# A change to a kernel

A Trainium2 kernel in raw Bass. Each change is traced through the code before it is run; then its result is given, and at the end why.

## The inputs

From the reference program:

~~~python
D_MODEL = 1024
BATCH = 1
SEQ = 512
DEPTH = 1
GLA_HEADS = 4
GLA_DK = 128
GLA_DV = 256
GLA_GATE_RANK = 16
GLA_TAU = 16.0
GLA_CHUNK = 64
NSA_HEADS = 8
NSA_GROUPS = 2
NSA_REP = NSA_HEADS // NSA_GROUPS
NSA_DH = 64
NSA_CMP_LEN = 32
NSA_CMP_STRIDE = 16
NSA_SLC_LEN = 64
NSA_N_SEL = 16
NSA_WINDOW = 512
NSA_Q_BLOCK = 128
D_FF = 2816
RMS_EPS = 1e-6
NEG = -1e30
GLA_QK_W = GLA_HEADS * GLA_DK
GLA_V_W = GLA_HEADS * GLA_DV
NSA_Q_W = NSA_HEADS * NSA_DH
NSA_KV_W = NSA_GROUPS * NSA_DH
NSA_GATE_W = NSA_HEADS * 3
IN_SPLITS = (GLA_QK_W, GLA_QK_W, GLA_V_W, GLA_V_W, GLA_GATE_RANK,
             NSA_Q_W, NSA_KV_W, NSA_KV_W, NSA_KV_W, NSA_KV_W, NSA_KV_W, NSA_KV_W,
             NSA_GATE_W, D_MODEL, D_MODEL)
IN_WIDTH = 4 * GLA_QK_W // 2 + 2 * GLA_V_W + GLA_GATE_RANK + NSA_Q_W + 6 * NSA_KV_W + NSA_GATE_W + 2 * D_MODEL
CHUNK = 64
MIX_WIDTH = D_MODEL
CONV_A_WIDTH = D_MODEL // 4
CONV_A_K = 3
CONV_B_WIDTH = D_MODEL // 4
CONV_B_K = 31
SB_HEAD_DIM = 64
def setup_inputs(seed=0):
    out = dict(first_inputs(seed))
    for name, value in second_inputs(seed + 1).items():
        if name != "x":
            out[name + "_2"] = value
    return out
def setup_inputs(seed=0):
    import zlib
    import numpy as np
    out = dict(_drawn_inputs(seed))
    spreads = {}
    factors = {'nsa_cmp_pe_k': 8.0,
     'g_attn_2': 4.689,
     'b_conv_b_2': 64.0,
     'ln_b_g_2': 64.0,
     'ln_b_b_2': 64.0,
     'g_ffn_2': 24.55,
     'g_final_2': 8.075}
    for name, (base, spread) in spreads.items():
        noise = np.random.default_rng([zlib.crc32(name.encode()), seed]).standard_normal(out[name].shape)
        drawn = base * np.exp(spread * noise) if base else spread * noise
        out[name] = jnp.asarray(drawn.astype(out[name].dtype))
    for name, factor in factors.items():
        out[name] = (out[name] * factor).astype(out[name].dtype)
    return out
~~~

## The kernel

This version passes the check below. Parts that the changes do not touch are left out, as marked.

~~~python
from collections import defaultdict
from contextlib import ExitStack
import numpy as np
import concourse.bass as bass
from concourse import mybir
F32 = mybir.dt.float32
F32R = mybir.dt.float32r
U32 = mybir.dt.uint32
ALU = mybir.AluOpType
ACT = mybir.ActivationFunctionType
AXX = mybir.AxisListType.X
P = 128
S = 512
D = 1024
TT = S // P
KD = D // P
# ... lines 17 to 19 left out
GLA_H, DK, DV, RANK, TAU, CHUNK = 4, 128, 256, 16, 16.0, 64
NCH = S // CHUNK
NH, NG, DH = 8, 2, 64
REP = NH // NG
CL, CS = 32, 16
NCMP = (S - CL) // CS + 1
D_FF, D_FF2 = 2816, 4096
CW, KA, KB = 256, 3, 31
# ... lines 28 to 39 stand in the diff
OFF1 = dict(zip(_w, np.cumsum([0] + list(_w.values()))[:-1].tolist()))
_w2 = dict(ab=256, ac=256, ah=256, glu=512, q=512, k=512, v=512)
OFF2 = dict(zip(_w2, np.cumsum([0] + list(_w2.values()))[:-1].tolist()))
CH = 1024
# ... lines 44 to 55 left out
def catalogue():
    out = defaultdict(list)
    def by_column(layer, w, c, nk=KD):
        here = CH // nk
        for a in range(0, len(c), here):
            out[layer].append((layer, w, 0, nk, c[a:a + here]))
    def by_row(layer, w, c, row0, nk):
        here = CH // len(c)
# ... lines 64 to 101 left out
CHUNKS = []
# ... lines 103 to 113 left out
CON, NCON = {}, 0
for _name, _n in _con:
    CON[_name] = (NCON, _n)
# ... lines 117 to 130 left out
    key = np.arange(S)[None, :] - (S - P)
    put("dist", np.where(key <= p, key - p, NEG))
    t = p + P * np.arange(TT)[None, :]
    end = CS * np.arange(NCMP) + CL - 1
# ... lines 135 to 145 left out
READ_BY = dict(gv_out="A", qk_out="D", nv_out="A", cv_out="A", gr_out="AD", nk_out="A", nq_out="A",
               mg_out="A", mn_out="A", pg_out="D", pn_out="D", ow_out="D", gate_out="A", up_out="D", down1_out="D",
# ... lines 148 to 161 left out
class Kernel:
    def __init__(self, nc, T, wstream, vectors, consts, out, outer):
        self.nc, self.T, self.wstream, self.vectors, self.consts, self.out = nc, T, wstream, vectors, consts, out
        self.sem = {name: outer.enter_context(nc.semaphore(name)) for name in SEMAPHORES}
        self.banks = [outer.enter_context(nc.psum_tensor(f"bank{i}", [P, 512], F32)) for i in range(8)]
        self.tile_bank, self.core_bank = {}, {}
        self.tile_of, self.act_count, self.dve_count = {}, [], []
        self.place_all()
    def place(self, name, at, shape, dt=F32):
        size = 4
        for n in shape:
            size *= n
        at = -(-at // 32) * 32
        assert at + size <= self.nc.sbuf_usable_end, (name, at, size)
        self.end = at + size
        return self.nc.alloc_sbuf_tensor_at(name, [P] + shape, dt, offset=at)
    def place_all(self):
        place = self.place
        top = (self.nc.sbuf_usable_end - 16 * 1024) // 32 * 32
        base = self.nc.sbuf_base
        self.con = place("con", base, [NCON])
# ... lines 183 to 191 left out
        self.h_hi = place("h_hi", self.end, [KD, S], F32R)
        self.h_lo = place("h_lo", self.end, [KD, S], F32R)
# ... lines 194 to 202 left out
        self.v_gla = place("v_gla", self.end, [TT, GLA_H * DV])
        self.qkd = place("qkd", self.end, [2, 3, S])
        self.decay = place("decay", self.end, [2, NCH])
# ... lines 206 to 211 stand in the diff
        self.reset = place("reset", self.end, [S])
        self.gs = place("gs", self.end, [5, S])
        self.w1_k = place("w1_k", top, [CL, P])
        self.kc_t = place("kc_t", at, [32])
        self.v4 = place("v4", self.end, [NG, REP * DH])
# ... lines 217 to 227 stand in the diff
        self.on_lo = place("on_lo", self.end, [4, S], F32R)
        self.probs = place("probs", at, [2, REP, S])
        self.probs_t = place("probs_t", self.end, [3, S])
        self.sc = place("nsa_stats", self.end, [3, 40])
        assert self.end <= top - 16 * 1024
# ... lines 233 to 262 left out
    def halves_of(self, n):
        if n in GUESTS:
            return self.guest_hi[GUESTS[n][1]], self.guest_lo[GUESTS[n][1]]
        return self.w_hi[:, SLOT[n], :], self.w_lo[:, SLOT[n], :]
    def C(self, name):
        o, n = CON[name]
        return self.con[:, o:o + n]
# ... lines 270 to 275 left out
SB_UNIT_START = [sum(SB_UNIT_WIDTH[:n]) for n in range(len(SB_UNITS))]
# ... lines 277 to 280 left out
def unit_of(i, b, g):
    return (i * 2 + b) * NG + g
def rstd_index(stage, i, which=1):
# ... lines 284 to 286 left out
def finish(*steps):
    for s in steps:
        for _ in s:
            pass
class Order:
# ... lines 292 to 294 left out
        self.freed, self.h_from, self.last_up = {}, ("norm", 0), None
        self.cat_order, self.guests = [], set()
    def wait_ge(self, name, value):
        if self.covered.get(name, 0) < value:
            self.covered[name] = value
            self.queue.wait_ge(self.k.sem[name], value)
    def tile(self, *key):
        return self.k.tile_of[key]
    def by_act(self, *key):
        return self.k.act_count[self.k.tile_of[key]]
    def by_dve(self, *key):
        return self.k.dve_count[self.k.tile_of[key]]
    def bring(self, most):
        end = min(len(CHUNKS), self.split + most)
        while self.split < end:
            n = self.split
            if n in GUESTS:
                if GUESTS[n][0] not in self.guests:
                    return
            elif n in BEFORE and BEFORE[n] not in self.freed:
                return
            self.split += 1
            self.split_chunk(n, SIZES[n], self.freed.get(BEFORE.get(n)))
    def next_chunk(self, layer):
        n = self.used
        self.used += 1
        assert CHUNKS[n][0] == layer, (CHUNKS[n][0], layer)
        return n
    def by_column(self, layer, evacuate, n_tiles, src="h", nk=KD, width=P, f0=0):
# ... lines 324 to 440 left out
    def gla_phase(self):
# ... lines 442 to 444 left out
        def fills():
# ... lines 446 to 449 left out
        front = self.gla_front(0)
        for n, _ in enumerate(self.by_row("gla v", self.gv_out, KD, halves=(1,))):
# ... lines 452 to 454 left out
        for h in range(GLA_H):
            front = self.gla_front(h + 1) if h + 1 < GLA_H else iter(())
            if h == GLA_H - 1:
                self.load_w1_k()
            for n, _ in enumerate(self.gla_head(h)):
                next(rest if n in FILLS[h] else front, None)
            finish(front)
        finish(rest)
    def compression_phase(self):
        self.compression_begin()
# ... lines 465 to 534 stand in the diff
            self.og_split(f)
        for j in range(0, KD, 2):
            finish(self.by_column("merge gates", self.mn_out, 2, f0=j))
# ... lines 538 to 548 left out
    def up2(self, g, t0, nt):
        done = 0 if g else AHEAD
        yield from self.by_column("up 2", self.ff_out, nt - done, f0=t0 + done)
    def ffn(self, layer, groups, up, down_out):
        self.ffn_begin(layer)
        if layer == 1:
            first = [(self.up_out if j % 2 else self.gate_out, j // 2) for j in range(AHEAD)]
        else:
            first = [(self.ff_out, f) for f in range(AHEAD)]
# ... lines 558 to 591 left out
    def second_mixers(self):
# ... lines 593 to 619 left out
        for _ in rows:
# ... lines 621 to 623 left out
        for _ in range(4):
# ... lines 625 to 667 left out
        self.wide_linear()
        finish(split_cat())
        self.h_from = ("cat",)
# ... lines 671 to 677 stand in the diff
    key_turn = key_value = nsa_out = og_split = mixed_split = out_begin = ffn_begin = exp_ln_tables = nothing
    second_begin = conv_a_tap = conv_b_tap = norm_b_step = one_linear_bank = wide_linear = nothing
    sb_scores = sb_logs = sb_sums = sb_values = sb_out = cat_split = final_gain = end = nothing
    def gv_out(self, n, i, t): pass
    def qk_out(self, f, t): pass
# ... lines 683 to 687 left out
    def mg_out(self, f, t): pass
# ... lines 689 to 715 left out
class Listing(Order):
# ... lines 717 to 719 left out
    def next_chunk(self, layer):
        CHUNKS.append(self.layers[layer].pop(0))
        return len(CHUNKS) - 1
    def bring(self, most):
        pass
# ... lines 725 to 727 left out
SIZES = [nk * len(c) for _, _, _, nk, c in CHUNKS]
assert max(SIZES) <= CH
GUESTS = {n: (layer, m) for layer in ("up 1", "up 2")
          for m, n in enumerate([n for n, c in enumerate(CHUNKS) if c[0] == layer][:AHEAD])}
# ... lines 732 to 738 stand in the diff
        self.k.tile_of[key] = len(self.k.act_count)
        for letter, counts in (("A", self.k.act_count), ("D", self.k.dve_count)):
            before = max((c for c in counts if c), default=0)
            counts.append(before + 1 if letter in READ_BY[key[0]] else None)
    def column_tile(self, t, key, *_):
        self.count(key)
# ... lines 745 to 750 stand in the diff
    def load(self, name, to, source):
        self.nc.sync.dma_start(to, source).then_inc(self.k.sem[name], 16)
    def setup(self):
        k = self.k
        first = CON["eps"][0] + CON["eps"][1]
        self.load("got_ident", k.con[:, 0:first], k.consts[:, 0:first])
        self.load("x0_load0", k.x0[:, 0, :], self.x_rows()[:, 0, :])
        self.load("got_vec", k.vec[:, :], k.vectors)
        self.load("x0_load1", k.x0[:, 1, :], self.x_rows()[:, 1, :])
        self.first_load(0)
        self.first_load(1)
# ... lines 762 to 767 stand in the diff
        at = P * sum(SIZES[:n])
        source = self.k.wstream[at:at + P * SIZES[n]].rearrange("(p n) -> p n", p=P)
        self.load(f"raw_load{n % NRAW}", self.k.w_raw[:, n % NRAW, 0:SIZES[n]], source)
    def split_chunk(self, n, *_):
        if n + NRAW < len(CHUNKS):
            self.wait_ge("w_lo_pool" if ON_POOL[n] else "w_lo_dve", LO_COUNT[n])
# ... lines 774 to 794 stand in the diff
        self.wait_ge("mx_lo_dve", KD // 2)
        self.wait_ge("mx_lo_pool", KD // 2)
        self.load("load_x1", k.x1[:, :, :], self.x_rows())
        self.gain("norm_mix_post", k.T["norm_mix_post"][0])
# ... lines 799 to 820 left out
class TensorProgram(Order):
    def __init__(self, k, queue):
        super().__init__(k, queue)
        self.ends = [[] for _ in range(8)]
        self.rings = dict(linear=[[0, 1], -1], core=[[2, 3, 4, 5, 6, 7], -1], score=[[2, 3], -1], turns=[[4, 5], -1],
                          values=[[6, 7], -1])
    def take(self, ring, key, *ends):
        ring = self.rings[ring]
        ring[1] = (ring[1] + 1) % len(ring[0])
        b = ring[0][ring[1]]
        for name, value in self.ends[b]:
            self.wait_ge(name, value)
        self.ends[b] = list(ends)
        self.k.core_bank[key] = b
        return self.k.banks[b]
    def take_linear(self, t):
        k = self.k
        ends = [(name, counts[t]) for name, counts in (("lin_act", k.act_count), ("lin_dve", k.dve_count))
                if counts[t] is not None]
        bank = self.take("linear", ("tile", t), *ends)
        return bank
    def chunk_ready(self, n):
        self.wait_ge("w_lo_pool" if ON_POOL[n] else "w_lo_dve", LO_COUNT[n])
    def input_of(self, src):
# ... lines 845 to 851 left out
        _, _, _, g = src
        return k.f_hi[:, g % 2, :, :], k.f_lo[:, g % 2, :, :]
    def input_ready(self, src, j, i=TT - 1):
# ... lines 855 to 865 left out
        else:
            _, layer, t0, _ = src
            self.wait_ge("f_lo_made", (layer - 1) * (D_FF // P) + t0 + j + 1)
    def column_tile(self, t, key, n, w, nk, width, src):
        c = len(CHUNKS[n][4])
        hi, lo = (a[:, 0:nk * c].rearrange("p (k c) -> p k c", k=nk) for a in self.k.halves_of(n))
# ... lines 872 to 874 left out
        for j in range(nk):
# ... lines 876 to 879 left out
            done = self.nc.tensor.matmul(o, hi[:, j, cols], in_lo[:, j, :], start=False, stop=(j == nk - 1))
        done.then_inc(self.k.sem["lin_done"], 1)
    def column_half(self, key, n, half, stage):
# ... lines 883 to 885 left out
        hi, lo = (a[:, 0:KD * c].rearrange("p (k c) -> p k c", k=KD) for a in k.halves_of(n))
# ... lines 887 to 891 left out
        for j in range(KD):
            self.wait_ge("h_lo_made", KD * newest + j + 1)
            self.chunk_ready(n)
            self.nc.tensor.matmul(o, hi[:, j, :], k.h_hi[:, j, tokens], start=(j == 0), stop=False)
            self.nc.tensor.matmul(o, lo[:, j, :], k.h_hi[:, j, tokens], start=False, stop=False)
# ... lines 897 to 902 stand in the diff
        o = self.take_linear(t)[:, 0:c]
        rows = slice(P * i, P * i + P)
        for j in range(nk):
            n = held[j // CHUNKS[held[0]][3]]
            at = j % CHUNKS[held[0]][3] * c
            hi, lo = (a[:, at:at + c] for a in self.k.halves_of(n))
# ... lines 909 to 912 left out
            done = self.nc.tensor.matmul(o, in_hi[:, j, rows], lo, start=False, stop=(j == nk - 1))
        done.then_inc(self.k.sem["lin_done"], 1)
    def setup(self):
        self.wait_ge("got_ident", 16)
    def gla_begin(self):
        self.wait_ge("got_con", 16)
    def a_turn(self):
        k = self.k
        bank = self.take("core", "a", ("a_low_made", 1))
        self.wait_ge("lin_act", self.by_act("nv_out", 0, TT - 1))
# ... lines 923 to 939 left out
        bank = self.take("core", ("gate", h), ("gate_dve", 5 * h + 1))
# ... lines 941 to 947 left out
        bank = self.take("core", ("attn", h), ("attn_made", h + 1))
# ... lines 949 to 955 left out
        bank = self.take("core", ("kd", h), ("kd_rows_made", h + 1))
# ... lines 957 to 972 left out
        bank = self.take("core", ("o", h, j), ("o_normed", 2 * h + j + 1))
# ... lines 974 to 984 left out
    def gla_norm(self, h):
        k = self.k
        bank = self.take("core", ("o_sumsq", h), ("o_rs", 2 * h + 1))
        self.wait_ge("o_squared", 2 * h + 2)
# ... lines 989 to 1004 stand in the diff
        bank = self.take("core", ("cmp", x), ends)
        self.wait_ge("hid_made", 3 * x + 3)
# ... lines 1007 to 1014 left out
    def cmp_score(self, i):
        k = self.k
        self.wait_ge("kc_made", 1)
        self.wait_ge("lin_act", self.by_act("nq_out", REP - 1))
# ... lines 1019 to 1025 left out
    def cmp_turn(self, i):
        k = self.k
        self.o_banks = [self.take("values", ("nsa_o", i, g), ("on_lo_made", 2 * i + g + 1)) for g in range(NG)]
        bank = self.take("turns", ("pc", i), ("pc_t_made", i + 1))
        self.wait_ge("cmp_dve", 10 * i + 10)
        for g in range(NG):
            m = self.nc.tensor.transpose(bank[:, P * g:P * g + P],
                                         k.pc[:, REP * g:REP * (g + 1), :].rearrange("p h n -> p (h n)"), k.C("ident"))
        m.then_inc(k.sem["pc_turned"], 1)
    def cmp_value(self, i):
        k = self.k
        self.wait_ge("v4_made", REP)
        self.wait_ge("pc_t_made", i + 1)
        self.wait_ge("lin_act", self.by_act("nv_out", 0, TT - 1))
        for g in range(NG):
            for j in range(REP):
                m = self.nc.tensor.matmul(self.o_banks[g][0:DH, P * j:P * j + P], k.v4[:, g, DH * j:DH * j + DH],
                                          k.pc_t[:, g, :], start=(j == 0), stop=False, skip_group_check=True)
        m.then_inc(k.sem["cmp_o"], 1)
    def key_score(self, u, j):
# ... lines 1046 to 1052 stand in the diff
    def key_turn(self, u, kb):
        k = self.k
        at = KEY_BEFORE[u] + kb
        bank = self.take("turns", ("turned", at), ("pt_made", at + 1))
        self.wait_ge("p_scaled_dve", 3 * u + 3)
        self.wait_ge("p_scaled_act", u + 1)
        for j in range(REP):
            m = self.nc.tensor.transpose(bank[:, P * j:P * j + P], k.probs[:, u % 2, j, P * kb:P * kb + P], k.C("ident"))
        m.then_inc(k.sem["p_turned"], 1)
    def key_value(self, u, kb):
        k = self.k
        i, b, g = KEY_UNITS[u]
        at = KEY_BEFORE[u] + kb
        self.wait_ge("pt_made", at + 1)
        vs = slice(P * b + DH * g, P * b + DH * g + DH)
        self.nc.tensor.matmul(self.o_banks[g][0:DH, :], k.nsa_v[:, kb, vs], k.probs_t[:, at % 3, :], start=False,
                              stop=(b == 1 and kb == i), skip_group_check=True).then_inc(k.sem["pv_done"], 1)
# ... lines 1070 to 1096 left out
        bank = self.take("z", ("z", h, n), ("a_made", 3 * h + n + 1))
# ... lines 1098 to 1104 left out
        bank = k.banks[k.core_bank["z", h, n]]
        self.wait_ge("sp_dve", SP_HEAD * h + SP_BEFORE[n] + SP_OPS[n])
        self.wait_ge("consts_r", 1)
        for j, c0 in SB_UNITS[n]:
# ... lines 1109 to 1127 left out
        for j, _ in SB_UNITS[n]:
# ... lines 1129 to 1132 left out
class ScalarProgram(Order):
    def act(self, out, in_, function, **how):
        return self.nc.scalar.activation(out, in_, function, **how)
    def exp_ln_tables(self):
        self.nc.scalar.preload_act_table_set("natural_log_exp_and_others")
    def bank(self, *key):
        return self.k.banks[self.k.core_bank[key]]
# ... lines 1140 to 1180 left out
        self.act(log, total, ACT.Ln, bias=k.C("eps")[:, 0:1], scale=1.0 / D).then_inc(k.sem["rstd_ln"], 1)
        self.wait_ge("rstd_ln", index + 1)
        self.act(out, log, ACT.Exp, scale=-0.5).then_inc(k.sem["rstd"], 1)
# ... lines 1184 to 1189 left out
    def scale(self, stage, i, t):
# ... lines 1191 to 1195 left out
        self.act(to[:, i, HALVES[1]], rows[:, i, HALVES[1]], ACT.Copy,
                 scale=k.stat[:, 1, 4, i:i + 1]).then_inc(k.sem["scaled_act"], 1)
        self.h_free = [None, t, self.last_up, t][stage]
    def turn(self, stage, i):
# ... lines 1200 to 1203 left out
        for half in range(2):
# ... lines 1205 to 1207 left out
                self.wait_ge("lin_done", self.tile("ow_out" if stage == 1 else "ow2_out", 1, i) + 1)
            if stage == 2:
                self.wait_ge("lin_done", self.last_up)
            for j in range(4):
                f = 4 * half + j
                self.act(k.h_hi[:, f, P * i:P * i + P], bank[:, P * j:P * j + P], ACT.Copy,
                         scale=k.V(gain, f)).then_inc(k.sem["h_hi_made"], 1)
    def copy_out(self, to, t, **how):
        k = self.k
        self.wait_ge("lin_done", t + 1)
        source = self.bank("tile", t)[0:to.shape[0]]
        self.act(to, source[:, 0:S], ACT.Copy, **how).then_inc(k.sem["lin_act"], 1)
    def sigmoid(self, to, t, signal, index):
        k = self.k
        self.wait_ge("lin_done", t + 1)
        self.act(to, self.bank("tile", t)[:, :], ACT.Exp, scale=-1.0).then_inc(k.sem["lin_act"], 1)
        self.wait_ge("lin_act", k.act_count[t])
        self.act(to, to, ACT.Ln, bias=1.0).then_inc(k.sem[signal], 1)
        self.wait_ge(signal, 2 * index + 1)
        self.act(to, to, ACT.Exp, scale=-1.0).then_inc(k.sem[signal], 1)
    def gv_out(self, n, i, t):
        self.copy_out(self.k.v_gla[:, i, HALVES[n]], t)
    def nv_out(self, n, i, t):
        k = self.k
        o = self.bank("tile", t)
        self.wait_ge("lin_done", t + 1)
        self.act(k.nsa_g[:, i, :], o[:, 2 * P:2 * P + 24], ACT.Exp, scale=-1.0).then_inc(k.sem["gate_exp"], 1)
        self.act(k.a_rows[:, i, :], o[:, 2 * P + 24:2 * P + 24 + RANK], ACT.Copy)
        self.act(k.nsa_v[:, i, :], o[:, 0:2 * P], ACT.Copy).then_inc(k.sem["lin_act"], 1)
    def cv_out(self, f, t):
        self.copy_out(self.k.kc_vc[:, f, :], t)
    def rr_of(self, f):
        return (self.k.rr if f < KD - 2 else self.k.rr_late)[:, f % 2, :]
    def gr_out(self, f, t):
        self.wait_ge("og_made", f - 1 if f > 1 else 0)
        self.sigmoid(self.rr_of(f), t, "r_sig", f)
    def nk_out(self, f, t):
        self.copy_out(self.k.nsa_k[:, f, :], t)
    def nq_out(self, f, t):
# ... lines 1247 to 1253 stand in the diff
    def ow_out(self, n, i, t):
        k = self.k
        o = self.bank("tile", t)
        self.wait_ge("lin_done", t + 1)
        self.square(0, i, n, o[:, :])
        super().ow_out(n, i, t)
    def gate_out(self, f, t):
        k = self.k
        self.wait_ge("f_lo_made", f - 1 if f > 1 else 0)
        self.wait_ge("lin_done", t + 1)
        self.act(k.ft[:, f % 2, :], self.bank("tile", t)[:, :], ACT.Silu).then_inc(k.sem["lin_act"], 1)
    def f_high(self, f, g, groups, down):
        k = self.k
        at = f - groups[g][0] - (D_FF // P if down == "down2_out" else 0)
        if g > 1:
            self.wait_ge("lin_done", self.tile(down, g - 2, 1, TT - 1) + 1)
        self.act(k.f_hi[:, g % 2, at, :], k.ft[:, f % 2, :], ACT.Copy).then_inc(k.sem["f_hi_made"], 1)
    def up_out(self, f, t):
        g = group_of(FFN1_GROUPS, f)
        self.wait_ge("lin_dve", self.k.dve_count[t])
# ... lines 1274 to 1323 left out
        self.act(e, e, ACT.Ln, bias=1.0).then_inc(k.sem["gate_act"], 1)
# ... lines 1325 to 1335 left out
        self.act(e, e, ACT.Exp, scale=1 / TAU).then_inc(k.sem["gate_act"], 1)
# ... lines 1337 to 1346 left out
    def gla_norm(self, h):
# ... lines 1348 to 1350 left out
        self.act(rs, self.bank("o_sumsq", h)[:, :], ACT.Ln, bias=k.C("eps")[:, 0:1],
                 scale=1.0 / DV).then_inc(k.sem["o_rs"], 1)
        self.wait_ge("o_rs", 2 * h + 1)
        self.act(rs, rs, ACT.Exp, scale=-0.5).then_inc(k.sem["o_rs"], 1)
    def cmp_silu(self, x):
        k = self.k
        self.wait_ge("hid_raw", x + 1)
        self.wait_ge("cmp_kv", x)
        self.act(k.hid[:, 0, 0:NCMP], self.bank("hid", x)[:, 0:NCMP], ACT.Exp,
                 scale=-1.0).then_inc(k.sem["hid_exp"], 1)
    def cmp_softmax(self, i):
        k = self.k
        p = k.pc[:, :, 0:NCMP]
        self.wait_ge("cmp_dve", 10 * i + 5)
        self.act(p, p, ACT.Exp).then_inc(k.sem["cmp_exp"], 1)
    def key_prob(self, u, j):
        k = self.k
# ... lines 1368 to 1375 stand in the diff
        i, b, g = KEY_UNITS[u]
        self.wait_ge("key_w", 2 * u + 2)
        for j in SCALED_BY_ACT:
            p = k.probs[:, u % 2, j, 0:P * (i + 1)]
            self.act(p, p, ACT.Copy, scale=k.sc[:, 2, 8 * (u % 2) + j:8 * (u % 2) + j + 1]).then_inc(
                k.sem["p_scaled_act"], 1)
    def key_turn(self, u, kb):
        k = self.k
        at = KEY_BEFORE[u] + kb
        self.wait_ge("p_turned", at + 1)
        if at > 2:
            self.wait_ge("pv_done", at - 2)
        self.act(k.probs_t[:, at % 3, :], self.bank("turned", at)[:, :], ACT.Copy).then_inc(k.sem["pt_made"], 1)
    def nsa_out(self, i):
        k = self.k
        self.wait_ge("pv_done", KEY_BEFORE[4 * i + 4])
        for g in range(NG):
            rows = slice(DH * g, DH * g + DH)
            o = self.bank("nsa_o", i, g)[0:DH, :].rearrange("p (f q) -> p f q", f=REP)
            self.act(k.on_hi[rows, :, P * i:P * i + P], o, ACT.Copy).then_inc(k.sem["on_hi_made"], 1)
    def og_split(self, f):
        k = self.k
        self.wait_ge("og_made", f + 1)
# ... lines 1399 to 1405 left out
    def norm_b_step(self, step):
# ... lines 1407 to 1413 left out
        if step == 2:
            self.wait_ge("nb_pe", 2)
            self.act(scratch[0], self.bank("norm_b", 1)[:, :], ACT.Ln, bias=k.C("eps")[:, 1:2],
                     scale=1.0 / CW).then_inc(k.sem["nb_act"], 1)
# ... lines 1418 to 1438 left out
        self.act(t, t, ACT.Exp, scale=-1.0).then_inc(k.sem["sp_act"], 1)
        self.wait_ge("sp_act", 3 * u + 2)
        self.act(t, t, ACT.Ln, bias=1.0).then_inc(k.sem["sp_act"], 1)
# ... lines 1442 to 1463 left out
class VectorProgram(Order):
    def bank(self, *key):
        return self.k.banks[self.k.core_bank[key]]
    def tt(self, out, a, b, op):
        return self.nc.vector.tensor_tensor(out, a, b, op)
# ... lines 1469 to 1560 left out
                                                ALU.mult).then_inc(k.sem["lin_dve"], 1)
        else:
            self.tt(qkd[:, 1, :], o, k.gs[:, 4, :], ALU.mult)
            self.tt(qkd[:, 2, :], o, k.gs[:, 1, :], ALU.mult).then_inc(k.sem["lin_dve"], 1)
# ... lines 1565 to 1592 left out
                                                ALU.mult).then_inc(k.sem["o_normed"], 1)
# ... lines 1594 to 1611 left out
            k.sem["lin_dve"], 1)
# ... lines 1613 to 1620 left out
    def f_low(self, f, g, t0):
        k = self.k
        hi = k.f_hi[:, g % 2, f - t0, :]
# ... lines 1624 to 1648 left out
            self.nc.vector.tensor_copy(a, o).then_inc(k.sem["lin_dve"], 1)
        else:
            self.wait_ge("lin_dve", self.by_dve("down1_out", g - 1, n, i))
            self.tt(a, a, o, ALU.add).then_inc(k.sem["lin_dve"], 1)
# ... lines 1653 to 1668 left out
    def glu_out(self, f, t):
        k = self.k
        if f >= 2:
            g = k.gb[:, f - 2, KB - 1:KB - 1 + S]
            self.wait_ge("glu_sig", 2 * (f - 2) + 2)
            self.tt(g, g, k.ct[f - 2], ALU.mult).then_inc(k.sem["glu_made"], 1)
    def ah_out(self, f, t):
        k = self.k
        u = k.ua[:, f, KA - 1:KA - 1 + S]
        self.wait_ge("lin_done", t + 1)
        self.wait_ge("lin_act", self.by_act("ac_out", f))
        self.tt(u, u, self.bank("tile", t)[:, :], ALU.mult).then_inc(k.sem["lin_dve"], 1)
    def ab_out(self, f, t):
        k = self.k
        super().ab_out(f, t)
        self.wait_ge("lin_done", t + 1)
        self.wait_ge("conv_a", KA * (f + 1))
        self.tt(k.cat[:, f, :], k.cat[:, f, :], self.bank("tile", t)[:, :], ALU.mult).then_inc(k.sem["lin_dve"], 1)
    def ow2_out(self, n, i, t):
        k = self.k
        x = k.x1[:, i, HALVES[n]]
        self.wait_ge("lin_done", t + 1)
        self.tt(x, x, self.bank("tile", t)[:, :], ALU.add).then_inc(k.sem["lin_dve"], 1)
# ... lines 1692 to 1704 stand in the diff
        a, b, c = (k.hid[:, n, 0:NCMP] for n in range(3))
        self.wait_ge("hid_exp", x + 1)
        self.nc.vector.tensor_scalar(b, a, 1.0, None, ALU.add).then_inc(k.sem["hid_made"], 1)
        self.wait_ge("hid_made", 3 * x + 1)
        self.nc.vector.reciprocal(b, b).then_inc(k.sem["hid_made"], 1)
        self.wait_ge("hid_made", 3 * x + 2)
        self.tt(c, self.bank("hid", x)[:, 0:NCMP], b, ALU.mult).then_inc(k.sem["hid_made"], 1)
    def cmp_project(self, x):
        k = self.k
        bank = self.bank("cmp", x)
        self.wait_ge("cmp_kv", x + 1)
        if x == 0:
            self.nc.vector.tensor_copy(k.kc_t[:, 0:NCMP], bank[:, 0:NCMP]).then_inc(k.sem["kc_made"], 1)
            return
        self.wait_ge("v4_zero", 1)
        for r in range(REP):
            self.nc.vector.tensor_copy(k.v4[32 * r:32 * r + NCMP, :, DH * r:DH * r + DH],
                                       bank[32 * r:32 * r + NCMP, 0:P].rearrange("p (g d) -> p g d", g=NG)).then_inc(
                k.sem["v4_made"], 1)
    def cmp_score(self, i):
        k = self.k
        distance = k.C("cmp_dist").rearrange("p (i n) -> p i n", n=NCMP)[:, i, :]
        self.wait_ge("pc_zero", 1)
        self.wait_ge("pc_turned", i)
        for g in range(NG):
            self.wait_ge("cmp_raw", 2 * i + g + 1)
            raw = self.bank("cmp_score", i, g)[:, 0:REP * NCMP].rearrange("p (h n) -> p h n", n=NCMP)
            self.tt(k.pc[:, REP * g:REP * (g + 1), 0:NCMP], raw, distance.unsqueeze(1).broadcast_to([P, REP, NCMP]),
                    ALU.add).then_inc(k.sem["cmp_dve"], 1)
    def cmp_softmax(self, i):
# ... lines 1735 to 1737 left out
        mx, sm, wt = (k.sc[:, n, 32:40] for n in range(3))
# ... lines 1739 to 1744 left out
        self.tt(p, p, over_keys(mx), ALU.subtract).then_inc(made, 1)
        self.wait_ge("cmp_dve", 10 * i + 4)
        self.tt(p, p, over_keys(k.C("slopes")), ALU.mult).then_inc(made, 1)
        self.wait_ge("cmp_exp", i + 1)
        self.nc.vector.tensor_reduce(sm, p, AXX, ALU.add).then_inc(made, 1)
# ... lines 1750 to 1753 left out
        self.tt(wt, wt, k.nsa_g[:, :, :].rearrange("p i (h b) -> p i h b", b=3)[:, i, :, 0], ALU.mult).then_inc(made, 1)
        self.wait_ge("cmp_dve", 10 * i + 8)
        self.tt(p, p, over_keys(wt), ALU.mult).then_inc(made, 1)
        self.wait_ge("cmp_dve", 10 * i + 9)
        self.tt(p, p, seen.unsqueeze(1).broadcast_to([P, NH, NCMP]), ALU.mult).then_inc(made, 1)
    def cmp_turn(self, i):
        k = self.k
        self.wait_ge("pc_turned", i + 1)
        self.wait_ge("cmp_o", i)
        self.nc.vector.tensor_copy(k.pc_t[:, :, :].rearrange("p g q -> p (g q)"), self.bank("pc", i)[:, 0:2 * P]).then_inc(
            k.sem["pc_t_made"], 1)
    def key_score(self, u, j):
# ... lines 1766 to 1780 stand in the diff
        c0 = 8 * (u % 2)
        sm, wt = k.sc[:, 1, c0:c0 + REP], k.sc[:, 2, c0:c0 + REP]
        gates = k.nsa_g[:, :, :].rearrange("p i (h b) -> p i h b", b=3)[:, i, REP * g:REP * (g + 1), 1 + b]
# ... lines 1784 to 1787 left out
        self.tt(wt, wt, gates, ALU.mult).then_inc(k.sem["key_w"], 1)
        self.wait_ge("key_w", 2 * u + 2)
        for j in range(REP):
            if j not in SCALED_BY_ACT:
                p = k.probs[:, u % 2, j, 0:P * (i + 1)]
                self.nc.vector.tensor_scalar(p, p, wt[:, j:j + 1], None, ALU.mult).then_inc(k.sem["p_scaled_dve"], 1)
    def nsa_out(self, i):
        k = self.k
        for g in range(NG):
            rows = slice(DH * g, DH * g + DH)
            o = self.bank("nsa_o", i, g)[0:DH, :].rearrange("p (f q) -> p f q", f=REP)
            at = (rows, slice(None), slice(P * i, P * i + P))
            self.wait_ge("on_hi_made", 2 * i + g + 1)
            self.tt(k.on_lo[at], o, k.on_hi[at].bitcast(F32), ALU.subtract).then_inc(k.sem["on_lo_made"], 1)
# ... lines 1802 to 1857 left out
        before = SP_HEAD * h + SP_BEFORE[n]
# ... lines 1859 to 1863 left out
        own = slice(SB_UNIT_START[n], SB_UNIT_START[n] + w)
        hi, lo = k.sp_hi[:, h % 2, own], k.sp_lo[:, h % 2, own]
# ... lines 1866 to 1896 left out
        self.nc.gpsimd.tensor_tensor(k.o_gla[:, f, :], k.o_gla[:, f, :], r, ALU.mult).then_inc(k.sem["og_made"], 1)
    def compression_begin(self):
        k = self.k
        self.wait_ge("og_made", KD - 2)
        self.nc.gpsimd.memset(k.v4[:, :, :], 0.0).then_inc(k.sem["v4_zero"], 1)
# ... lines 1902 to 1923 left out
    return next(g for g, (t0, nt) in enumerate(groups) if t0 <= f < t0 + nt)
# ... lines 1925 to 1953 left out
    for _, name, row0, nk, c in plan():
# ... lines 1955 to 1960 left out
_DIRECT = ["x", "gla_w_alpha2", "norm_mix_post",
# ... lines 1962 to 1972 left out
    T = {name: give(name, inputs[name]) for name in _DIRECT}
# ... lines 1974 to 1984 left out
    consts = give("constants", constants())
# ... lines 1986 to 1989 left out
~~~

## The check

Each version is built for the chip and then run in the instruction-level simulator with its race detector on. The run must end, and the outputs must be finite and agree with the reference within bounds. A version can fail by a data race, a semaphore race, a deadlock, NaN or inf, wrong values, a read of memory that it has not written, or a refusal by the build. The simulator fills memory that was never written with NaN and refuses most reads of bytes that still belong to an earlier tile.

## Change 1, to the kernel above

~~~diff
--- before.py
+++ after.py
@@ -28,12 +28,10 @@
 SLOPES = 2.0 ** (-8.0 * (np.arange(NH) + 1) / NH)
 SBH = 8
 FILLS = [(1, 3, 6), (1, 4), (1, 4), (0, 2, 4)]
-FILL_EVERY = 5
 SCALED_BY_ACT = (3,)
 PACE = 2
-LEAD = 2
 AHEAD = 4
-GATE_STEPS = (4, 14, 24, 36, 50, 66, 84, 104)
+PIECES = [(2, 1, 1), (2, 1, 1), (2, 1, 0), (2, 1, 0)]
 FILL2_STEPS = (0, 3, 6, 9, 12, 15, 20, 24, 30, 36, 37)
 _w = dict(gq=512, gk=512, gv=1024, gr=1024, ga=16, nq=512, kc=128, vc=128, ks=128, vs=128, kw=128,
           vw=128, gate=24, mg=1024, mn=1024)
@@ -206,6 +204,8 @@
         self.kd_rows = place("kd_rows", self.end, [TT, P])
         self.states = place("states", self.end, [NCH - 1, DV])
         self.a_rows = place("a_rows", self.end, [TT, RANK])
+        self.pe_t = place("pe_t", self.end, [2, CL])
+        self.w2 = place("w2", self.end, [2, P])
         assert self.end <= top
         self.a_low = place("a_low", top, [S])
         self.w_alpha = place("w_alpha", self.end, [GLA_H * DK])
@@ -217,11 +217,9 @@
         at = self.end
         self.rr_late = place("rr_late", at, [2, S])
         self.w1_v = place("w1_v", self.end, [CL, P])
-        self.pe_t = place("pe_t", self.end, [2, CL])
-        self.w2 = place("w2", self.end, [2, P])
-        self.windows = place("windows", self.end, [CL, NCMP])
+        self.windows = place("windows", self.end, [2, CL, NCMP])
         self.hid = place("hid", self.end, [3, 32])
-        assert self.end <= top - 16 * 1024
+        assert self.end <= top
         self.mix_gates = place("mix_gates", top - 16 * 1024, [KD, S])
         self.nsa_q = place("nsa_q", top, [4, S])
         self.on_hi = place("on_hi", top, [4, S], F32R)
@@ -465,70 +463,91 @@
         def late_fills():
             yield from self.by_column("gla r", self.gr_out, 2, f0=KD - 2)
             yield from self.by_column("nsa q", self.nq_out, REP)
-        def compression():
-            for x in range(2):
-                self.cmp_windows(x)
-                for l in range(CL):
-                    self.cmp_hidden(x, l)
-                    if l % 4 == 3:
-                        yield
+        late = late_fills()
+        for x in range(2):
+            self.cmp_windows(x)
+        for x in range(2):
+            next(late)
+            if x:
+                self.cmp_project(0)
+            self.cmp_hidden(x)
+            self.cmp_silu(x)
+        next(late)
+        self.cmp_project(1)
+        finish(late)
+    def gate_pieces(self):
+        for f in range(KD):
+            n, t = self.next_chunk("merge gates"), self.t
+            self.t += 1
+            for j in range(KD):
+                self.column_piece(t, ("mg_out", f), n, j)
+                if f and j == 1:
+                    self.mg_log(f - 1)
+                if f and j == 3:
+                    self.mg_inverse(f - 1)
+                if j == 5:
+                    self.bring(1)
+                if j == KD - 1:
+                    self.mg_out(f, t)
+                    self.freed[n] = t
                 yield
-                self.cmp_silu(x)
-                yield
-                self.cmp_project(x)
-                yield
-        late = late_fills()
-        for n, _ in enumerate(compression()):
-            if n % FILL_EVERY == 0 or n > 20:
-                next(late, None)
-        finish(late)
-    def key_scores(self, i, b, g):
-        u = unit_of(i, b, g)
-        for j in range(REP):
-            self.key_score(u, j)
-            yield
-            self.key_prob(u, j)
-        yield
-        self.key_weigh(u)
-    def key_values(self, i, b, g):
-        u = unit_of(i, b, g)
-        self.key_turn(u, 0)
-        for kb in range(i + 1):
-            if kb < i:
-                self.key_turn(u, kb + 1)
-            yield
-            self.key_value(u, kb)
-        if (b, g) == (1, 1):
-            self.nsa_out(i)
-            yield
+        self.mg_log(KD - 1)
+        self.mg_inverse(KD - 1)
+        self.bring(1)
     def nsa_phase(self):
         self.nsa_begin()
-        def cmp_scores(i):
-            self.cmp_score(i)
-            yield
-            self.cmp_softmax(i)
-            yield
-        def cmp_values(i):
-            self.cmp_turn(i)
-            yield
-            self.cmp_value(i)
-        def core():
-            behind = iter(())
-            for i in range(TT):
-                for b, g in ((None, 0), (0, 0), (0, 1), (1, 0), (1, 1)):
-                    front = cmp_scores(i) if b is None else self.key_scores(i, b, g)
-                    for n, _ in enumerate(front):
-                        if n >= LEAD:
-                            next(behind, None)
-                        yield
-                    yield from behind
-                    behind = cmp_values(i) if b is None else self.key_values(i, b, g)
-            yield from behind
-        gate_tiles = self.by_column("merge gates", self.mg_out, KD)
-        for n, _ in enumerate(core()):
-            if n in GATE_STEPS:
-                next(gate_tiles, None)
-        finish(gate_tiles)
+        pieces = self.gate_pieces()
+        def fill(n):
+            for _ in range(n):
+                next(pieces, None)
+        def values(prev, scores, fills):
+            i, b, g = prev
+            if b is None:
+                self.cmp_turn(i)
+                next(scores, None)
+                fill(fills[1])
+                self.cmp_value(i)
+                next(scores, None)
+                return
+            u = unit_of(i, b, g)
+            self.key_turn(u, 0)
+            next(scores, None)
+            fill(fills[1])
+            for kb in range(i + 1):
+                if kb < i:
+                    self.key_turn(u, kb + 1)
+                if kb:
+                    fill(fills[2])
+                self.key_value(u, kb)
+                next(scores, None)
+            if (b, g) == (1, 1):
+                self.nsa_out(i)
+        def scores(i, b, g):
+            for j in range(REP):
+                self.key_score(unit_of(i, b, g), j)
+                self.key_prob(unit_of(i, b, g), j)
+                yield
+        prev = None
+        for i in range(TT):
+            for b, g in ((None, 0), (0, 0), (0, 1), (1, 0), (1, 1)):
+                if b is None:
+                    here = iter(())
+                    self.cmp_score(i)
+                    self.cmp_softmax(i)
+                else:
+                    here = scores(i, b, g)
+                    next(here)
+                    next(here)
+                if prev:
+                    if prev[1] is not None:
+                        self.key_weigh(unit_of(*prev))
+                    fill(PIECES[i][0])
+                    values(prev, here, PIECES[i])
+                finish(here)
+                prev = i, b, g
+        self.key_weigh(unit_of(*prev))
+        values(prev, iter(()), PIECES[-1])
+        finish(pieces)
     def merge_phase(self):
         self.wide_linear()
         for f in range(KD):
@@ -671,7 +690,7 @@
     def nothing(self, *_):
         pass
     setup = first_load = a_turn = x0_squares = residual = scale = turn = split_chunk = nothing
-    column_tile = column_half = row_tile = nothing
+    column_tile = column_half = column_piece = row_tile = mg_log = mg_inverse = nothing
     gla_begin = gla_gate_in = gla_gate_sum = gla_gate_exp = gla_attn = gla_kd = gla_update = gla_state = nothing
     gla_out = gla_norm = load_w1_k = compression_begin = cmp_windows = cmp_hidden = cmp_silu = cmp_project = nothing
     nsa_begin = cmp_score = cmp_softmax = cmp_turn = cmp_value = key_score = key_prob = key_weigh = nothing
@@ -732,7 +751,7 @@
 REGULAR = [n for n in range(len(CHUNKS)) if n not in GUESTS]
 SLOT = {n: r % NW for r, n in enumerate(REGULAR)}
 BEFORE = {n: REGULAR[r - NW] for r, n in enumerate(REGULAR) if r >= NW}
-ON_POOL = [n % 5 == 0 for n in range(len(CHUNKS))]
+ON_POOL = [n % 5 == 4 for n in range(len(CHUNKS))]
 LO_COUNT = [sum(ON_POOL[m] == ON_POOL[n] for m in range(n + 1)) for n in range(len(CHUNKS))]
 class Tally(Order):
     def count(self, key):
@@ -745,6 +764,9 @@
     def column_half(self, key, n, half, stage):
         if half == 1:
             self.count(key)
+    def column_piece(self, t, key, n, j):
+        if j == 0:
+            self.count(key)
     def row_tile(self, t, key, *_):
         self.count(key)
 class SyncProgram(Order):
@@ -762,6 +784,7 @@
         self.load("x0_load2", k.x0[:, 2, :], self.x_rows()[:, 2, :])
         self.first_load(2)
         self.load("x0_load3", k.x0[:, 3, :], self.x_rows()[:, 3, :])
+        self.load("got_con", k.con[:, first:NCON], k.consts[:, first:NCON])
     def x_rows(self):
         return self.k.T["x"].rearrange("a (i p) d -> (a p) i d", p=P)
     def first_load(self, n):
@@ -774,21 +797,19 @@
             self.first_load(n + NRAW)
     def gla_begin(self):
         k = self.k
-        first = CON["eps"][0] + CON["eps"][1]
-        self.load("got_con", k.con[:, first:NCON], k.consts[:, first:NCON])
-        self.load("load_alpha", self.k.w_alpha[0:RANK, :], self.k.T["gla_w_alpha2"][0])
-    def load_w1_k(self):
-        self.wait_ge("lin_dve", self.by_dve("qk_out", 2 * GLA_H - 1))
-        k = self.k
-        self.load("load_w1k", k.w1_k[:, :, :].rearrange("p l o -> p (l o)"), k.T["w1_k"])
-    def compression_begin(self):
-        k = self.k
-        self.wait_ge("o_normed", 2 * GLA_H)
-        self.wait_ge("og_made", KD - 2)
+        self.load("load_alpha", k.w_alpha[0:RANK, :], k.T["gla_w_alpha2"][0])
         self.load("load_pek", k.pe_t[:, 0, :], k.T["pe_k"])
         self.load("load_pev", k.pe_t[:, 1, :], k.T["pe_v"])
         self.load("load_w2k", k.w2[:, 0, :], k.T["w2_k"])
         self.load("load_w2v", k.w2[:, 1, :], k.T["w2_v"])
+    def load_w1_k(self):
+        self.wait_ge("lin_dve", self.by_dve("qk_out", 2 * GLA_H - 1))
+        k = self.k
+        self.load("load_w1k", k.w1_k[:, :, :].rearrange("p l o -> p (l o)"), k.T["w1_k"])
+    def compression_begin(self):
+        k = self.k
+        self.wait_ge("o_normed", 2 * GLA_H)
+        self.wait_ge("og_made", KD - 2)
         self.load("load_w1v", k.w1_v[:, :, :].rearrange("p l o -> p (l o)"), k.T["w1_v"])
     def out_begin(self):
         k = self.k
@@ -897,6 +918,17 @@
             done = self.nc.tensor.matmul(o, hi[:, j, :], k.h_lo[:, j, tokens], start=False, stop=(j == KD - 1))
         if half == 1:
             done.then_inc(k.sem["lin_done"], 1)
+    def column_piece(self, t, key, n, j):
+        k = self.k
+        hi, lo = (a[:, P * j:P * j + P] for a in k.halves_of(n))
+        o = self.take_linear(t) if j == 0 else k.banks[k.core_bank["tile", t]]
+        self.input_ready("h", j)
+        self.chunk_ready(n)
+        self.nc.tensor.matmul(o[:, :], hi, k.h_hi[:, j, :], start=(j == 0), stop=False)
+        self.nc.tensor.matmul(o[:, :], lo, k.h_hi[:, j, :], start=False, stop=False)
+        done = self.nc.tensor.matmul(o[:, :], hi, k.h_lo[:, j, :], start=False, stop=(j == KD - 1))
+        if j == KD - 1:
+            done.then_inc(k.sem["lin_done"], 1)
     def row_tile(self, t, key, held, i, nk, src):
         c = len(CHUNKS[held[0]][4])
         in_hi, in_lo = self.input_of(src)
@@ -989,16 +1021,15 @@
         for j in range(2):
             m = self.nc.tensor.matmul(bank[:, :], k.C("ones"), k.qkd[:, h % 2, 1 + j, :], start=(j == 0), stop=(j == 1))
         m.then_inc(k.sem["o_sumsq"], 1)
-    def cmp_hidden(self, x, l):
-        k = self.k
-        if l == 0:
-            self.hid_bank = self.take("core", ("hid", x), ("hid_exp", x + 1), ("hid_made", 3 * x + 3))
-            self.wait_ge("load_w1v" if x else "load_w1k", 16)
-            self.wait_ge("win_made", 2 * x + 2)
-        m = self.nc.tensor.matmul(self.hid_bank[:, 0:NCMP], (k.w1_v if x else k.w1_k)[:, l, :], k.windows[:, l, :],
-                                  start=(l == 0), stop=(l == CL - 1))
-        if l == CL - 1:
-            m.then_inc(k.sem["hid_raw"], 1)
+    def cmp_hidden(self, x):
+        k = self.k
+        bank = self.take("core", ("hid", x), ("hid_exp", x + 1), ("hid_made", 3 * x + 3))
+        self.wait_ge("load_w1v" if x else "load_w1k", 16)
+        self.wait_ge("win_made", 2 * x + 2)
+        for l in range(CL):
+            m = self.nc.tensor.matmul(bank[:, 0:NCMP], (k.w1_v if x else k.w1_k)[:, l, :], k.windows[:, x, l, :],
+                                      start=(l == 0), stop=(l == CL - 1))
+        m.then_inc(k.sem["hid_raw"], 1)
     def cmp_project(self, x):
         k = self.k
         ends = ("v4_made", REP) if x else ("kc_made", 1)
@@ -1046,7 +1077,7 @@
         k = self.k
         i, b, g = KEY_UNITS[u]
         rows = slice(DH * g, DH * g + DH)
-        bank = self.take("score", ("score", u, j), ("key_max", 8 * u + 2 * j + 1))
+        bank = self.take("score", ("score", u, j), ("key_max", 4 * u + j + 1))
         self.wait_ge("lin_act", self.by_act("nk_out", b))
         self.nc.tensor.matmul(bank[:, 0:P * (i + 1)], k.nsa_q[rows, j, P * i:P * i + P], k.nsa_k[rows, b, 0:P * (i + 1)],
                               start=True, stop=True).then_inc(k.sem["key_raw"], 1)
@@ -1247,7 +1278,19 @@
         self.wait_ge("hid_raw", 1)
         self.copy_out(self.k.nsa_q[:, f, :], t, scale=self.k.C("q_scale")[:, f:f + 1])
     def mg_out(self, f, t):
-        self.sigmoid(self.k.mix_gates[:, f, :], t, "mg_sig", f)
+        k = self.k
+        self.wait_ge("lin_done", t + 1)
+        self.act(k.mix_gates[:, f, :], self.bank("tile", t)[:, :], ACT.Exp, scale=-1.0).then_inc(k.sem["lin_act"], 1)
+    def mg_log(self, f):
+        k = self.k
+        m = k.mix_gates[:, f, :]
+        self.wait_ge("lin_act", self.by_act("mg_out", f))
+        self.act(m, m, ACT.Ln, bias=1.0).then_inc(k.sem["mg_sig"], 1)
+    def mg_inverse(self, f):
+        k = self.k
+        m = k.mix_gates[:, f, :]
+        self.wait_ge("mg_sig", 2 * f + 1)
+        self.act(m, m, ACT.Exp, scale=-1.0).then_inc(k.sem["mg_sig"], 1)
     def mn_out(self, f, t):
         self.wait_ge("mixed", f - 1 if f > 1 else 0)
         self.sigmoid(self.k.nsa_gates[:, f % 2, :], t, "mn_sig", f)
@@ -1368,8 +1411,8 @@
         i, b, g = KEY_UNITS[u]
         c0 = 8 * (u % 2)
         p = k.probs[:, u % 2, j, 0:P * (i + 1)]
-        self.wait_ge("key_max", 8 * u + 2 * j + 2)
-        self.act(p, p, ACT.Exp, scale=float(SLOPES[REP * g + j]), bias=k.sc[:, 0, c0 + REP + j:c0 + REP + j + 1],
+        self.wait_ge("key_max", 4 * u + j + 1)
+        self.act(p, p, ACT.Exp, scale=-1.0, bias=k.sc[:, 0, c0 + j:c0 + j + 1],
                  accum_out=k.sc[:, 1, c0 + j:c0 + j + 1]).then_inc(k.sem["key_exp"], 1)
     def key_weigh(self, u):
         k = self.k
@@ -1692,13 +1735,13 @@
         super().ow2_out(n, i, t)
     def cmp_windows(self, x):
         k = self.k
+        self.wait_ge("o_normed", 2 * GLA_H)
         self.wait_ge("load_pev" if x else "load_pek", 16)
         self.wait_ge("lin_act", self.by_act("cv_out", x))
-        self.wait_ge("hid_raw", x)
         for half in range(2):
             blocks = k.kc_vc[:, x, :].rearrange("p (n l) -> p l n", l=CS)[:, :, half:half + NCMP]
             own = slice(CS * half, CS * half + CS)
-            self.tt(k.windows[:, own, :], blocks, k.pe_t[:, x, own].unsqueeze(2).broadcast_to([P, CS, NCMP]),
+            self.tt(k.windows[:, x, own, :], blocks, k.pe_t[:, x, own].unsqueeze(2).broadcast_to([P, CS, NCMP]),
                     ALU.add).then_inc(k.sem["win_made"], 1)
     def cmp_silu(self, x):
         k = self.k
@@ -1766,15 +1809,13 @@
         k = self.k
         i, b, g = KEY_UNITS[u]
         width, c0 = P * (i + 1), 8 * (u % 2)
-        mx, mb = (k.sc[:, 0, c + j:c + j + 1] for c in (c0, c0 + REP))
+        least = k.sc[:, 0, c0 + j:c0 + j + 1]
         self.wait_ge("key_raw", 4 * u + j + 1)
         if u > 1:
             self.wait_ge("p_turned", KEY_BEFORE[u - 1])
         self.nc.vector.tensor_tensor_reduce(k.probs[:, u % 2, j, 0:width], self.bank("score", u, j)[:, 0:width],
-                                            k.C("dist")[:, S - width:S], 1.0, -3e38, ALU.add, ALU.max, mx).then_inc(
-            k.sem["key_max"], 1)
-        self.wait_ge("key_max", 8 * u + 2 * j + 1)
-        self.tt(mb, mx, k.C("minus_slopes")[:, REP * g + j:REP * g + j + 1], ALU.mult).then_inc(k.sem["key_max"], 1)
+                                            k.C("dist")[:, S - width:S], -float(SLOPES[REP * g + j]), 3e38, ALU.add,
+                                            ALU.min, least).then_inc(k.sem["key_max"], 1)
     def key_weigh(self, u):
         k = self.k
         i, b, g = KEY_UNITS[u]
~~~

### Trace

1. Hunks in order.
   - Constants: `FILL_EVERY`, `LEAD` and `GATE_STEPS` go, `PIECES` comes.
   - `pe_t` (256 B) and `w2` (1024 B) move behind `a_rows`. `windows` doubles to `[2, CL, NCMP]`, and its bound becomes `top`.
   - Compression and NSA schedules are rewritten. `gate_pieces` cuts each merge-gate tile into eight pieces.
   - `ON_POOL` changes phase. `Tally.column_piece` counts at j == 0.
   - Sync: `got_con` moves to `setup`, and the `pe_t`/`w2` loads move to `gla_begin`.
   - PE: `column_piece`, a whole-loop `cmp_hidden`, and `key_max` at one increment per head.
   - ACT: the gate sigmoid is split in three, and `key_prob` gets scale -1.
   - DVE: `cmp_windows` waits `o_normed`, and `key_score` uses a negative slope with min.

2. Space. `windows` is 2·32·31·4 = 7936 B, formerly 3968. From the second `at`, the old layout is 4096 + 16384 + 256 + 1024 + 3968 + 384 = 26112 B, which the old assert kept below `top - 16384`. The new one is 4096 + 16384 + 7936 + 384 = 28800 B, 2688 more, against a bound 16384 looser. That fits. The GLA list grows by 1280 B. From `v_gla` it is 16384 + 12288 + 64 + 2048 + 7168 + 256 + 1280 = 39488 B. If `kc_t` starts at or before `v_gla`, the old assert gives top at least 2176 + 26112 + 16384 = 44672 B past the first `at`. Even a 4096 B buffer ahead of `v_gla` gives 43584. No refusal.

3. Do `windows` or `hid` clash with `mix_gates` at `top - 16 KiB`? The first `mg_out(0)` waits `lin_done` of a tile whose matmuls follow `cmp_project(1)` in PE order. The Trainium skill's TensorE page says matmuls complete in program order, so PE reads of `hid`, `w2` and `windows` are over. The DVE writes of `windows` preceded those reads through `win_made`. Closed.

4. Do `windows` overwrite live GLA data? They lie about 22.6 KB past the first `at`, over `qkd` or its neighbours. DVE waits `self.wait_ge("o_normed", 2 * GLA_H)`, value 8. Normalisation needs `o_rs`, which needs the PE sum that reads `qkd`. Head 3's PE reads are therefore complete.

5. `pe_t`/`w2` loads now go out in `gla_begin` with no wait. Does an earlier buffer occupy those bytes? The placement of `x0` and the row buffers is left out. The readers still wait `load_pek`/`load_pev`; the `w2` wait in `cmp_project` is unseen but unchanged. `got_con` writes only the persistent `con` tail, and PE waits it at 16.

6. `late_fills` ordering. Formerly PE issued `cmp_hidden` l = 0..3 first. It waited `win_made`, thus `load_pek`, thus `og_made` 6, before the tile of `gr_out(6)`. Now `next(late)` comes first. ACT's `gr_out(6)` waits `og_made` 5 and `lin_done`, then writes `rr_late[0]`, at 2176..4224 past the first `at`. Which readers could remain? Those of `v_gla` are PE matmuls, already complete at `lin_done`. If `rr` lies at that `at`, `rr[1]` (2048..4096) is read by Pool's product f = 5, and `og_made` 5 covers only f = 0..4. The placement of `rr` is in left-out lines. The v4 memset waits only `og_made` 6, which hints that `rr` is there. Whether ACT has another ordering behind Pool's f = 5 is unseen too. This remains open.

7. Rest of compression. `nq_out(0)` writes `nsa_q` over `w1_k`; it waits `hid_raw` 1, and its tile follows both hidden loops. `cmp_silu(1)` waits `cmp_kv` 1, and `cmp_project(0)` was emitted before it. `w1_v` loads after `o_normed` 8. There are six late tiles: three by `next`, three by `finish`. No cycle.

8. Pieces. Each merge-gate chunk is nk = 8, c = 128, so `P * j` selects block j. For f = 0, j = 0 takes bank 0 or 1, j = 7 raises `lin_done`, and `start` is set only on the first matmul. Interleaved matmuls use banks 2..7, so no `first_mm` clears this bank. ACT runs `mg_out(0)` at j = 7, `mg_log(0)` at f = 1 j = 1, then `mg_inverse(0)` on `mg_sig` 1. For f = 7 the tail calls give 15 then 16, so `2f+1` matches. `bring(1)` can only split over a slot whose tile is already in `freed`, hence already emitted; no deadlock.

9. Key arithmetic. The output is -slope·(raw + dist), and `least` is its minimum, equal to -slope·max. ACT forms exp(-out + least) = exp(slope·(x - max)), as before. A masked entry is about +1e30·slope, and its exp is 0. Init 3e38 is neutral for min. `key_max` is 4u+j+1 for both ACT and the bank reuse: u = 0, j = 0 gives 1; u = 15, j = 3 gives 64, the total.

10. Key schedule. For u = 2, DVE waits `p_turned` at `KEY_BEFORE[1]`, the turns of unit 0, emitted while unit 1 was `here`. `key_weigh(u-1)` comes after all four `key_prob` of u-1 and before its turns. For u = 15 the closing `key_weigh` and `values` stand after the loop. `nsa_out(i)` precedes `cmp_turn(i+1)`, so the `on_lo_made` ends can be met. `on_hi` overwrites columns of `nsa_q` for block i only, after all of its scores. `cmp_score(i+1)` waits `pc_turned` i+1, already emitted.

11. Stats. `least` and the sums use columns c0 + j with u % 2. Reuse at u + 2 is behind `p_turned`, which follows the scaling, and that comes after the reads of both.

12. Weighing. Counts, arithmetic, banks and space close. The riskiest access is ACT's earlier write of `rr_late` in step 6, which would be a race if `rr` shares those bytes and nothing else orders Pool's f = 5. For `v_gla`, `self.wait_ge("lin_done", t + 1)` closes it. The early `pe_t` load is a smaller risk. The printed lines establish no failure, so a pass is the forecast, with a data race as the main alternative.

Verdict before the run: it passes the check (chance of passing: 62 in 100).

### Result

The version failed with a data race.

~~~text
RaceCondition: Single-core race (core 0)
WRITE(rr_late_84) without proper synchronization with prior op READ(rr_68) which is Pool instruction #20, but this WRITE is only synchronized with Pool instructions through #19.
Prior Instruction I-12373 :  PL TensorTensor wait:S[lin_dve]>=14 out=[dt.float32@o_gla_63_set+2560:[[4096, 128], [1, 512]]] in=[dt.float32@o_gla_63_set+2560:[[4096, 128], [1, 512]], dt.float32@rr_68_set+512:[[1024, 128], [1, 512]]] op=AluOpType.mult  update:S[og_made]++1
Current Instruction I-8248 : ACT Activation wait:S[lin_done]>=31 out=[dt.float32@rr_late_84_set:[[1024, 128], [1, 512]]] in=[dt.float32@bank0_set:[[512, 128], [1, 512]], 0, -1, 0] func=ActivationFunctionType.Exp  update:S[lin_act]++1
~~~

## Trying a fix

Step 6 found it: ACT writes `rr_late` under `og_made` 5, while Pool #20, product f = 5 (`o_gla` + 2560, `rr` + 512), raises `og_made` to 6; ACT reaches only #19. `gr_out` must wait `KD - 2` for late tiles, which also orders the later `kc_t` write.

~~~diff
--- before.py
+++ after.py
@@ -1271,5 +1271,5 @@
         return (self.k.rr if f < KD - 2 else self.k.rr_late)[:, f % 2, :]
     def gr_out(self, f, t):
-        self.wait_ge("og_made", f - 1 if f > 1 else 0)
+        self.wait_ge("og_made", KD - 2 if f >= KD - 2 else f - 1 if f > 1 else 0)
         self.sigmoid(self.rr_of(f), t, "r_sig", f)
     def nk_out(self, f, t):
~~~

`og_made` 6 puts Pool's read of `rr[1]` before ACT's write of `rr_late[0]`; tile 7 already waited 6. The `rr` gates of f = 0..5 come earlier in ACT order, so no cycle is visible. ACT's `hid_exp` then carries the order to the DVE write of `kc_t`. The main risk is a second fault in the new NSA schedule or in chunk splitting, which the early stop hid. A pass is more likely than not. Chance of passing: 77 in 100.

The patched version passed the check.

The run confirms the raised count: the check passes; the patched version was not run on a chip. It cures the fault, giving up overlap of ACT's first late write, and of what stands behind it on ACT, with Pool's f = 5 product. For f = 7 the value stays 6. That `kc_t` needs this wait is not shown: its place relative to `rr` rests on left-out lines. By the printed order, a wait for `og_made` 6 on PE before the f = 6 tile would also order the pair; that was not run.

## Why change 1 failed

The passing kernel ordered this pair through a longer chain. Sync waited `og_made` at `KD - 2` before `load_pek`, DVE's `cmp_windows(0)` waited that load, and PE's `cmp_hidden(0, 0)` waited `win_made` before the tile of `gr_out(6)`.

The deciding rule, from the Trainium skill's architecture page, is that engines are ordered only by semaphores. On a chip, Pool could multiply by ACT's new exponentials and give wrong values. How often is not run.

The trace in hindsight. Step 6 reached the exact pair and the right arithmetic, then left it open. Step 12 turned that into a forecast of a pass.

The printed code pointed the other way. `kc_t` starts at the first `at` with `v4` right behind it, and Pool's memset of `v4` waits `og_made` at `KD - 2`. `rr_late`, placed behind `v4`, exists only for f of 6 and up, which suggests that late tiles must avoid something in use. Step 6 noticed the memset but drew nothing from the separate buffer, which it named.

Step 6 also noted `og_made` 6 in the old chain and that the moved tile now comes first, but never said that the moved load cuts the chain too, nor that the new `self.wait_ge("o_normed", 2 * GLA_H)` is a count about normalisation that says nothing of Pool's product. That lost protection deserved more weight than an unseen replacement.

The placement of `rr` itself is left out, so certainty was not available. The byte sums of step 2 recount correctly. The patched version passed, so the rest of the new schedule, which the early stop had left unchecked, met the check too.

To carry over. When a change moves a load or a tile out of a wait chain, list every buffer reuse which that chain ordered, and check that each later writer is still ordered after the last reader's increment, by its own wait or by a chain that remains. An alias not printed but hinted by neighbouring waits should count as a likely fault once its only visible protection is gone.
